# A change to a kernel

A Trainium2 kernel in raw Bass. Each change is traced through the code before it is run; then its result is given, and at the end why.

## The inputs

From the reference program:

~~~python
D_MODEL = 1024
BATCH = 1
SEQ = 256
DEPTH = 2
GRID_W = 64
CTX_LEN = 256
EPS = 1e-6
ROPE_THETA = 10000.0
Q_BLOCK = 128
D_MIX = D_MODEL
DA_HEADS = 4
DA_QK = 32
DA_V = 2 * DA_QK
DA_WIDTH = DA_HEADS * DA_V
DA_IN = 2 * DA_HEADS * 2 * DA_QK + DA_HEADS * DA_V
SSD_HEADS = 8
SSD_P = 64
SSD_INNER = SSD_HEADS * SSD_P
SSD_GROUPS = 2
SSD_STATE = 64
SSD_CONV = 3
SSD_CHUNK = 128
SSD_CONV_DIM = SSD_INNER + 2 * SSD_GROUPS * SSD_STATE
SSD_IN = SSD_INNER + SSD_CONV_DIM + 2 * SSD_HEADS
MLA_HEADS = 4
MLA_Q_RANK = 256
MLA_KV_RANK = 128
MLA_NOPE = 64
MLA_ROPE = 32
MLA_V = 64
MLA_WIDTH = MLA_HEADS * MLA_V
MLA_IN = MLA_Q_RANK + MLA_KV_RANK + MLA_ROPE
MLA_SCALE = (MLA_NOPE + MLA_ROPE) ** -0.5
IN_WIDTH = DA_IN + SSD_IN + MLA_IN
N_EXPERTS = 16
N_GROUPS = 4
TOP_K = 2
D_EXPERT = 512
kernel_name = 'hybrid_dit_diffattn_ssd_mla_moe'
~~~

The reference program's inputs, by name, type and shape:

~~~text
x: float32 [1, 256, 1024]
c: float32 [1, 1024]
ctx: float32 [1, 256, 1024]
c_ctx: float32 [1024]
norm_mix_g: float32 [2, 1024]
norm_ffn_g: float32 [2, 1024]
w_mod: float32 [2, 1024, 6144]
b_mod: float32 [2, 6144]
w_in: float32 [2, 1024, 2480]
w_out: float32 [2, 1024, 1024]
da_lambda: float32 [2, 4, 32]
da_subln_g: float32 [2, 64]
ssd_conv_w: float32 [2, 3, 768]
ssd_conv_b: float32 [2, 768]
ssd_dt_bias: float32 [2, 2, 8]
ssd_a_log: float32 [2, 2, 8]
ssd_d: float32 [2, 8]
ssd_norm_g: float32 [2, 512]
mla_q_norm_g: float32 [2, 256]
mla_kv_norm_g: float32 [2, 128]
mla_w_uq: float32 [2, 256, 384]
mla_w_ukv: float32 [2, 128, 512]
router_w: float32 [1024, 16]
router_bias: float32 [16]
exp_w_gate: float32 [2, 16, 1024, 512]
exp_w_up: float32 [2, 16, 1024, 512]
exp_w_down: float32 [2, 16, 512, 1024]
final_norm_g: float32 [1024]
~~~

## The kernel

This version passes the check below. Parts that the changes do not touch are left out, as marked.

~~~python
import math
from contextlib import ExitStack
import numpy as np
import concourse.bass as bass
from concourse import mybir
ALU = mybir.AluOpType
ACT = mybir.ActivationFunctionType
F32 = mybir.dt.float32
I32 = mybir.dt.int32
BF16 = mybir.dt.bfloat16
PARTS = 3
AX = mybir.AxisListType
P = 128
DM = 1024
KT = DM // P
NCTX, NLAT = 256, 256
T = NCTX + NLAT
TT = T // P
DEPTH = 2
GRID_W = 64
EPS = 1e-6
DA_H, DA_QK, DA_V = 4, 32, 64
SSD_H, SSD_P, SSD_N, SSD_INNER = 8, 64, 64, 512
QR, KVR = 256, 128
NOPE, ROPE = 64, 32
HD = NOPE + ROPE
IN_W = 2480
COL_QK, COL_V, COL_Z, COL_X, COL_BC, COL_DT = 0, 512, 768, 1280, 1792, 2048
NE, NG, DE = 16, 4, 512
DA_SCALE = DA_QK ** -0.5
MLA_SCALE = HD ** -0.5
V_BMOD, V_GMIX, V_GFFN, V_CONVW, V_CONVB, V_QG, V_KVG, V_SSDG, V_SUBG, V_FING, V_CCTX, V_C, NVEC = (
    0, 48, 56, 64, 82, 88, 90, 91, 95, 96, 104, 112, 120)
NVECS = (NVEC, V_FING)
V_GATE_MIX, V_GATE_FFN = 16, 40
B_DTB, B_ALOG, B_D, B_LAM, B_RB, NB = 0, 16, 32, 40, 168, 184
C_ID, C_MF, C_MB, C_ROT, C_COS, C_SIN, C_MROT, C_MCOS, C_MSIN, C_PE, C_PG, C_IOTA, C_TOK, NCONST = (
    0, 128, 256, 384, 512, 768, 1024, 1152, 1408, 1664, 1680, 1684, 1812, 1816)
RING = 4
SLOT = 4096
PER_EXPERT = 3
GROUP = 4
GATHERS = 4
MOD_BANK = 7
DEPTH_GROUPS = 3
MOD_PARTS = [(l, g, kk) for l in range(DEPTH) for g in range(DEPTH_GROUPS) for kk in range(5)]
LAG_OUT, LAG_NORM, LAG_TURN, LAG_PLACE = 7, 8, 9, 10
STEPS = NE // GROUP - 1
NOWHERE = 4096
def shape_constants():
# ... lines 51 to 61 left out
    rows = NLAT // GRID_W
    row = np.repeat(np.arange(rows), GRID_W).astype(np.float32)
    col = np.tile(np.arange(GRID_W), rows).astype(np.float32)
    nf = DA_QK // 4
    inv = np.float32(10000.0) ** (-np.arange(nf, dtype=np.float32) / np.float32(nf))
    ang = np.concatenate([row[:, None] * inv, col[:, None] * inv], axis=-1)
    cos, sin = np.cos(ang).T, np.sin(ang).T
    for m in range(P):
# ... lines 70 to 80 left out
def lam_init(layer):
    return 0.8 - 0.6 * math.exp(-0.3 * layer)
def attention_units(layer):
    return [(kind, t, hh, NCTX if P * t < NCTX else T)
            for t in range(0 if layer == 0 else NCTX // P, TT) for kind in ("da", "ml") for hh in range(DA_H)]
def state_steps(layer):
    return [(0, 0, 1), (1, 1, 0), (0, 1, 2), (1, 0, 3), (0, 2, 3), (1, 3, 2)]
def chunk_place(kind, n):
    if kind == 2:
        return PER_EXPERT * n + 4 if n < NE - 1 else PER_EXPERT * NE - 1
    return kind if n == 0 else PER_EXPERT * n - 1 + kind
CHUNK_AT = {chunk_place(kind, n): (kind, n) for kind in range(3) for n in range(NE)}
def head_part(s, lag):
    g, rest = divmod(s - lag, DA_H)
    return g if rest == 0 and g >= 0 else None
def z_after(layer, n):
    tiles = {1: 0, 3: 1, 5: 2} if layer == 0 else {1: 2, 3: 3}
    return tiles.get(n)
class Tally:
    def __init__(self, sem):
        self.sem, self.n = sem, 0
    def by(self, instruction):
        instruction.then_inc(self.sem, 1)
        self.n += 1
        return self.n
def hybrid_dit_kernel(nc, consts, x, c, ctx, c_ctx, norm_mix_g, norm_ffn_g, w_mod, b_mod, w_in, w_out, da_lambda,
                      da_subln_g, ssd_conv_w, ssd_conv_b, ssd_dt_bias, ssd_a_log, ssd_d, ssd_norm_g, mla_q_norm_g,
                      mla_kv_norm_g, mla_w_uq, mla_w_ukv, router_w, router_bias, exp_w_gate, exp_w_up, exp_w_down,
                      final_norm_g, out):
    with ExitStack() as stack:
        def sb(name, *shape, dtype=F32):
            return stack.enter_context(nc.sbuf_tensor(name, list(shape), dtype))
        sems = {}
        def S(name, layer=None):
            key = name if layer is None else f"{name}_{layer}"
            if key not in sems:
                sems[key] = stack.enter_context(nc.semaphore(key))
            return sems[key]
        FIRST_T = [0, 2]
# ... lines 120 to 132 left out
        gain = sb("gain", P, DEPTH, 2, KT, 2)
        wuq = sb("wuq", P, 2, DA_H * HD)
        wukv = sb("wukv", P, 512)
        rw = sb("rw", P, KT, NE)
        rstd = sb("rstd", P, T)
        small = sb("small", P, 64)
# ... lines 139 to 149 left out
        def take(n, where=None):
            a = at[0] if where is None else where
            if where is None:
                at[0] += n
            return arena[:, a:a + n]
# ... lines 155 to 194 left out
        hid_t = take(DE, moe_at + 9 * DM).rearrange("p (f s) -> p f s", s=P)
        counts_at = moe_at + 7 * DM + 512 + 192
        tri_bf, ones_bf = (take(P // 2, counts_at + 64 * i).bitcast(BF16) for i in range(2))
        chosen_bf = take(TT * NE // 2, counts_at + 128).bitcast(BF16).rearrange("p (t e) -> p t e", e=NE)
        u_tok = y_tok2
        vecrows = take(DEPTH * P, moe_at).rearrange("p (l n) -> p l n", l=DEPTH)
        tok = y_tok
        squares = take(KT * T, 0).rearrange("p (k t) -> p k t", t=T)
        u_rows = [nc.dram_tensor(f"u_rows{l}", (T - P * FIRST_T[l], DM), F32, kind="Internal").ap() for l in range(DEPTH)]
        y_rows = [nc.dram_tensor(f"y_rows{l}", (2 * T, DM), F32, kind="Internal").ap() for l in range(DEPTH)]
        ps = stack.enter_context(nc.psum_tensor("ps", [P, 8, 512], F32))
        chunks = []
        for g in range(3):
            chunks += [("mod", 0, g, k) for k in range(4)]
            if g == 0:
                chunks += [("in", 0, n, 0) for n in ("x", "bcv", "dtm", "qk", "z")]
        chunks += [("mod", 1, g, k) for g in range(3) for k in range(4)]
        chunks += [("out", 0, n, 0) for n in range(2)]
        moe_base = [len(chunks)]
        after = [("in", 1, n, 0) for n in ("x", "bcv", "dtm", "qk", "z")] + [("out", 1, n, 0) for n in range(2)]
        second = len(chunks) + NE * PER_EXPERT
        moe_base.append(second + len(after))
        ring_at = {k: i for i, k in enumerate(chunks)}
        ring_at.update({k: second + i for i, k in enumerate(after)})
        landed = [[S(f"ring_landed{s}", l) for s in range(RING)] for l in range(DEPTH)]
        def landed_sem(i):
            return landed[int(i >= second)][i % RING]
        pairs = [i for k, i in ring_at.items() if k[2] == "bcv"]
        def landed_count(i):
            start = second if i >= second else 0
            return 16 * sum(2 if j in pairs else 1 for j in range(start, i + 1) if j % RING == i % RING)
        IN_COLS = {"x": (COL_X, 512), "qk": (COL_QK, 512), "z": (COL_Z, 512), "dtm": (COL_DT, 432)}
        def first_column(layer, name, m):
            return P * FIRST_T[layer] if (name, m) in (("xbc", 5), ("lat", 0), ("lat", 1)) else 0
        def squares_of(name):
            return squares if name.endswith("ffn") else u
        NORMS = ["0mix", "0ffn", "1mix", "1ffn", "final"]
        eights = {n: 8 * i for i, n in enumerate(NORMS)}
        squares_base = dict(zip(NORMS, (0, 8, 16, 16 + TT - FIRST_T[0], 24 + TT - FIRST_T[0])))
        ready_base = dict(zip(NORMS, (0, 16, 32, 48, 56)))
        units0 = len(attention_units(0))
        def ut_count(layer, t, half):
            return 2 * (TT * layer + t - FIRST_T[layer]) + half
        entry = {}
        released = {}
        filled, evacuated = S("bank_filled"), S("bank_evacuated")
        vec_loads, bcast_loads = [], []
        for row, n, src in ((V_BMOD, 48, b_mod), (V_GMIX, 8, norm_mix_g), (V_GFFN, 8, norm_ffn_g),
                            (V_CONVW, 18, ssd_conv_w.rearrange("l a n -> l (a n)")), (V_CONVB, 6, ssd_conv_b),
                            (V_QG, 2, mla_q_norm_g), (V_KVG, 1, mla_kv_norm_g), (V_SSDG, 4, ssd_norm_g)):
            vec_loads.append((vecrows[row:row + n, :, :], src.rearrange("l (r p) -> r l p", p=P)))
        for a in range(2):
            vec_loads.append((vecrows[V_SUBG:V_SUBG + 1, :, 64 * a:64 * a + 64],
                              da_subln_g.rearrange("l (r p) -> r l p", r=1)))
        for row, src in ((V_FING, final_norm_g), (V_CCTX, c_ctx), (V_C, c[0])):
            vec_loads.append((vecrows[row:row + 8, 0, :], src.rearrange("(r p) -> r p", p=P)))
        for l in range(DEPTH):
            for at_b, n, src in ((B_DTB, 16, ssd_dt_bias[l].rearrange("a n -> (a n)")),
                                 (B_ALOG, 16, ssd_a_log[l].rearrange("a n -> (a n)")),
                                 (B_D, 8, ssd_d[l]), (B_LAM, 128, da_lambda[l].rearrange("a n -> (a n)")),
                                 (B_RB, 16, router_bias)):
                bcast_loads.append((bcast[:, l, at_b:at_b + n], src.partition_broadcast(P)))
        n_vec_dmas, n_bcast_dmas = len(vec_loads), len(bcast_loads) + 1
        block = stack.enter_context(nc.Block())
        def alone(engine):
            engine.sem_inc(S("carriers"), 1)
        @block.tensor
        def _(pe):
            def wait_chunk(key):
                i = ring_at[key]
                pe.wait_ge(landed_sem(i), landed_count(i))
                return ring[:, i % RING, :]
            def open_bank(name):
                i = len(entry)
                entry[name] = i
                if i >= 2:
                    pe.wait_ge(evacuated, i - 1)
                return ps[:, i % 2, :]
            def close_bank(last):
                last.then_inc(filled, 1)
            def read_back(name):
                pe.wait_ge(evacuated, entry[name] + 1)
            def tr(dst, src):
                n = src.shape[0]
                return nc.tensor.transpose(dst, src, ident[0:n, 0:n])
            def modulation(part):
                l, g, kk = part
                group = DEPTH_GROUPS * l + g
                bank = ps[:, MOD_BANK, :]
                if kk == 4:
                    pe.wait_ge(S("modrow_ready"), group + 1)
                    for s in range(4):
                        last = tr(bank[:, P * s:P * s + P], modrow[:, P * s:P * s + P])
                    last.then_inc(S("mod_turned"), 1)
                    return
                if kk == 0 and group:
                    pe.wait_ge(S("mod_placed"), group)
                w = wait_chunk(("mod", l, g, kk)).rearrange("p (k n) -> p k n", k=2)
                for k2 in range(2):
                    k = 2 * kk + k2
                    for j in range(4):
                        last = nc.tensor.matmul(bank[32 * j:32 * j + 32, :], cond[:, k, :],
                                                w[:, k2, 512 * j:512 * j + 512], start=(k == 0), stop=(k == 7),
# ... lines 298 to 300 left out
            def spare(n):
                for k in range(mod_done[0], min(mod_done[0] + n, len(MOD_PARTS))):
                    modulation(MOD_PARTS[k])
                mod_done[0] += n
            mod_done = [0]
            def mean_square(name, ready, src, n, c0):
                bank = open_bank(name)
                for k in range(n):
                    pe.wait_ge(ready[0], ready[1] + k + 1)
                    last = nc.tensor.matmul(bank[:, 0:T - c0], ones_mean[:, :], src[:, k, c0:T], start=(k == 0),
                                            stop=(k == n - 1))
                close_bank(last)
            def norm_mean(name, c0):
                pe.wait_ge(S("squares_summed"), NORMS.index(name) + 1)
                bank = open_bank(f"ms{name}")
                close_bank(nc.tensor.matmul(bank[:, 0:T - c0], ones_mean[:, :], rstd[:, c0:T], start=True, stop=True))
            def feature_major(name, w, n, c0, ready=None, width=P, row=0):
                bank = open_bank(name)
                for k in range(KT):
                    if ready is not None:
                        pe.wait_ge(S("u_ready"), ready + 2 * (k + 1))
                    last = nc.tensor.matmul(bank[row:row + width, 0:T - c0], w[:, k, n:n + width], u[:, k, c0:T],
                                            start=(k == 0), stop=(k == KT - 1))
                close_bank(last)
# ... lines 325 to 331 left out
            def in_chunk(l, n):
                width = 432 if n == "dtm" else 512
                w = wait_chunk(("in", l, n, 0))
                return w[:, 0:KT * width].rearrange("p (k n) -> p k n", n=width)
            def free_chunk(key, name):
                released[ring_at[key]] = (filled, entry[name] + 1)
            def project(l):
                first = FIRST_T[l]
                w = in_chunk(l, "x")
                for m in range(4):
                    feature_major(f"xbc{l}{m}", w, P * m, 0, ready_base[f"{l}mix"] if m == 0 else None)
                free_chunk(("in", l, "x", 0), f"xbc{l}3")
                w = in_chunk(l, "bcv")
                for m in range(2):
                    feature_major(f"xbc{l}{4 + m}", w, P * m, first_column(l, "xbc", 4 + m))
                for i in range(2):
                    token_major(f"v{l}{i}", w, 256, 256, [2 * i, 2 * i + 1])
                free_chunk(("in", l, "bcv", 0), f"v{l}1")
                w = in_chunk(l, "dtm")
                for m in range(3):
                    feature_major(f"lat{l}{m}", w, 16 + P * m, first_column(l, "lat", m))
                bank = open_bank(f"kr{l}")
                for k in range(KT):
                    for col, row in ((0, 0), (16 + QR + KVR, NOPE)):
                        last = nc.tensor.matmul(bank[row:row + ROPE, :], w[:, k, col:col + ROPE], u[:, k, :],
                                                start=(k == 0), stop=(k == KT - 1), tile_position=(0, row))
                close_bank(last)
                free_chunk(("in", l, "dtm", 0), f"kr{l}")
            def turn_steps(l):
                read_back(f"kr{l}")
                bank = open_bank(f"dt{l}")
                for t in range(TT):
                    last = tr(bank[:, 16 * t:16 * t + 16], rstd[0:16, P * t:P * t + P])
                close_bank(last)
            def project_qk(l, m):
                feature_major(f"qk{l}{m}", in_chunk(l, "qk"), P * m, 0 if m >= 2 or l == 0 else NCTX)
                if m == 3:
                    free_chunk(("in", l, "qk", 0), f"qk{l}3")
            def project_z(l, t):
                token_major(f"z{l}{t}", in_chunk(l, "z"), 0, 512, [t])
                if t == TT - 1:
                    free_chunk(("in", l, "z", 0), f"z{l}{TT - 1}")
            def latents_mean(l):
                c0 = P * FIRST_T[l]
                mean_square(f"cqms{l}", (S("latent_sq"), 3 * l), latent_sq, 2, c0)
                mean_square(f"ckvms{l}", (S("latent_sq"), 3 * l + 2), latent_sq[:, 2:3, :], 1, 0)
            def latents_up(l):
                c0 = P * FIRST_T[l]
                pe.wait_ge(S("wu_landed"), 32 * (l + 1))
                pe.wait_ge(S("latent_normed"), 3 * l + 3)
                for hh in range(DA_H):
                    bank = open_bank(f"qm{l}{hh}")
                    for m in range(2):
                        last = nc.tensor.matmul(bank[0:HD, 0:T - c0], wuq[:, m, HD * hh:HD * hh + HD],
                                                latent[:, m, c0:T], start=(m == 0), stop=(m == 1))
                    close_bank(last)
                for hh in range(DA_H):
                    bank = open_bank(f"km{l}{hh}")
                    close_bank(nc.tensor.matmul(bank[0:NOPE, :], wukv[:, P * hh:P * hh + NOPE], latent[:, 2, :],
                                                start=True, stop=True))
                wv = wukv[:, :].rearrange("p (h n) -> p h n", n=P)[:, :, NOPE:P]
                for i in range(2):
                    bank = open_bank(f"vm{l}{i}")
                    for j in range(2):
                        t = 2 * i + j
                        last = nc.tensor.matmul(bank[:, 256 * j:256 * j + 256].rearrange("p (h n) -> p h n", h=4),
                                                latent[:, 2, P * t:P * t + P], wv,
                                                start=True, stop=True)
                    close_bank(last)
            def rotate(l):
                for m in range(4):
                    if m == 2 and l == 0:
                        project_z(l, TT - 1)
                    read_back(f"qk{l}{m}")
                    bank = open_bank(f"qkrot{l}{m}")
                    close_bank(nc.tensor.matmul(bank[:, 0:NLAT], cst[:, C_ROT:C_ROT + P], qk[:, m, NCTX:T],
                                                start=True, stop=True))
                for hh in range(DA_H):
                    read_back(f"qm{l}{hh}")
                    bank = open_bank(f"qmrot{l}{hh}")
                    close_bank(nc.tensor.matmul(bank[0:HD, 0:NLAT], cst[0:HD, C_MROT:C_MROT + HD],
                                                qm[0:HD, hh, NCTX:T], start=True, stop=True))
                    spare(1)
                read_back(f"kr{l}")
                bank = open_bank(f"krrot{l}")
                close_bank(nc.tensor.matmul(bank[NOPE:HD, 0:NLAT],
                                            cst[NOPE:HD, C_ROT + NOPE:C_ROT + HD], km[NOPE:HD, 0, NCTX:T],
                                            start=True, stop=True))
                spare(1)
            def scan_start(l):
                pe.wait_ge(S("xbc_ready"), 6 * l + 6)
                for t in range(TT):
                    bank = open_bank(f"xs{l}{t}")
                    for m in range(4):
                        last = tr(bank[:, P * m:P * m + P], xbc[:, m, P * t:P * t + P])
                    close_bank(last)
# ... lines 428 to 486 left out
            def y_transposes(l, t, count):
                pe.wait_ge(S("y_normed", l), count)
                bank = open_bank(f"yT{l}{t}")
                for m in range(4):
                    last = tr(bank[:, P * m:P * m + P], y_acc[:, P * m:P * m + P])
                close_bank(last)
# ... lines 493 to 563 left out
            def router(l):
                c0 = P * FIRST_T[l]
                bank = open_bank(f"logits_t{l}")
                for k in range(KT):
                    pe.wait_ge(S("u_ready"), ready_base[f"{l}ffn"] + (2 if l == 0 else 1) * (k + 1))
                    last = nc.tensor.matmul(bank[0:NE, 0:T - c0], rw[:, k, :], u[:, k, c0:T], start=(k == 0),
                                            stop=(k == KT - 1))
                close_bank(last)
# ... lines 572 to 650 left out
                    def turn_hidden(q, n):
                        pe.wait_ge(S("hid_ready", l), p * NE + q * GROUP + (n + 1))
                        for f in range(4):
                            last = tr(ps[:, 5, P * f:P * f + P], hid[:, P * f:P * f + P])
                        last.then_inc(S("hid_turned", l), 1)
# ... lines 656 to 677 left out
            def add_experts(l):
                for i, t in enumerate(range(FIRST_T[l], TT)):
                    pe.wait_ge(S("y_combined", l), i + 1)
                    for half in range(2):
                        bank = open_bank(f"y{l}{t}{half}")
                        for m in range(4):
                            k = 4 * half + m
                            last = tr(bank[:, P * m:P * m + P], y_tok[:, t, P * k:P * k + P])
                        close_bank(last)
            pe.wait_ge(S("const_landed"), 16 * (1 + n_vec_dmas))
            pe.wait_ge(S("ones_ready"), 2)
            bank = open_bank("vecs")
            for l in range(DEPTH):
                last = tr(bank[:, P * l:P * l + NVECS[l]], vecrows[0:NVECS[l], l, :])
            close_bank(last)
            for t in range(TT):
# ... lines 694 to 737 left out
        def _(dve):
            step = Tally(S("vector_step"))
            read = Tally(evacuated)
            def link(ins):
                dve.wait_ge(step.sem, step.by(ins))
            def claim(name):
                assert read.n == entry[name], (name, read.n, entry[name])
                dve.wait_ge(filled, read.n + 1)
                return ps[:, read.n % 2, :]
            def emptied(ins):
                read.by(ins)
            def own_read():
                dve.wait_ge(read.sem, read.n)
# ... lines 751 to 772 left out
            def spare(n):
                for k in range(mod_done[0], min(mod_done[0] + n, len(MOD_PARTS))):
                    modulation(MOD_PARTS[k])
                mod_done[0] += n
# ... lines 777 to 787 left out
            def norm(name, c0):
                bank = claim(f"ms{name}")
                emptied(ts(rstd[:, c0:T], bank[:, 0:T - c0], EPS, None, ALU.add))
                if name == "0mix":
                    spare(5)
                dve.wait_ge(S("rstd_ready"), NORMS.index(name) + 1)
                for k in range(KT):
                    tt(u[:, k, c0:T], h[:, k, c0:T], rstd[:, c0:T], ALU.mult).then_inc(S("u_scaled"), 1)
# ... lines 796 to 814 left out
            def take_steps(l):
                bank = claim(f"dt{l}")[:, 0:64].rearrange("p (t d h) -> p d t h", t=TT, d=2)
                emptied(tt(sc[:, 0, :].rearrange("p (d t h) -> p d t h", d=2, t=TT), bank,
                           bcast[:, l, B_DTB:B_DTB + 16].rearrange("p (d h) -> p d h", d=2).unsqueeze(2)
                           .to_broadcast([P, 2, TT, SSD_H]), ALU.add))
            def take_qk(l, m):
                c0 = 0 if m >= 2 or l == 0 else NCTX
                emptied(v.tensor_copy(qk[:, m, c0:T], claim(f"qk{l}{m}")[:, 0:T - c0]))
            def take_z(l, t):
                emptied(v.tensor_copy(z[:, t, :], claim(f"z{l}{t}")))
            def latents_mean(l):
                c0 = P * FIRST_T[l]
                bank = claim(f"cqms{l}")
                emptied(ts(r_lat[:, 0, c0:T], bank[:, 0:T - c0], DM / QR, EPS, ALU.mult, ALU.add))
                bank = claim(f"ckvms{l}")
                emptied(ts(r_lat[:, 1, :], bank, DM / KVR, EPS, ALU.mult, ALU.add))
# ... lines 831 to 838 left out
            def latents_up(l):
                c0 = P * FIRST_T[l]
                for hh in range(DA_H):
                    emptied(v.tensor_copy(qm[0:HD, hh, c0:T], claim(f"qm{l}{hh}")[0:HD, 0:T - c0]))
                for hh in range(DA_H):
                    emptied(v.tensor_copy(km[0:NOPE, hh, :], claim(f"km{l}{hh}")[0:NOPE, :]))
                for i in range(2):
                    emptied(v.tensor_copy(v_ml[:, 2 * i:2 * i + 2, :],
                                          claim(f"vm{l}{i}").rearrange("p (t n) -> p t n", n=256)))
            def rope(dst, bank, cos, sin, r):
                emptied(tt(rope_tmp[r, :], bank[r, 0:NLAT], sin[r, :], ALU.mult))
                link(tt(dst, dst, cos[r, :], ALU.mult))
                own_read()
                link(tt(dst, dst, rope_tmp[r, :], ALU.add))
            def rotate(l):
                cos, sin = cst[:, C_COS:C_COS + NLAT], cst[:, C_SIN:C_SIN + NLAT]
# ... lines 855 to 866 left out
            def steps_start(l):
                stt(sc[:, 1, :], sc[:, 0, :], -1.0, sc[:, 0, :], ALU.mult, ALU.max).then_inc(S("dt_abs"), 1)
            def steps_one(l):
                dve.wait_ge(S("dt_exp"), 2 * l + 1)
                ts(sc[:, 3, :], sc[:, 2, :], 1.0, None, ALU.add).then_inc(S("dt_u"), 1)
# ... lines 872 to 918 left out
            def scan_tiles(l):
                first = FIRST_T[l]
                for i, t in enumerate(range(first, TT)):
# ... lines 922 to 942 left out
                    dve.wait_ge(S("y_summed", l), i + 1)
                    for d, dst in ((1, y_two), (0, y_acc)):
                        last = tt(dst.rearrange("p (g h n) -> p g h n", g=2, h=4),
                                  ps[:, 5:7, 256 * d:256 * d + 256].rearrange("p g (h n) -> p g h n", h=4),
                                  sc[:, 3, 32 * d + 8 * t:32 * d + 8 * t + 8].rearrange("p (g h) -> p g h", g=2)
# ... lines 948 to 957 left out
            def y_norm(l, t):
                i = t - FIRST_T[l]
                dve.wait_ge(S("y_gated", l), i + 1)
                dve.wait_ge(S("y_squared", l), i + 1)
                ts(y_acc, y_acc, small[:, 0:1], None, ALU.mult).then_inc(S("y_normed", l), 1)
            def y_turned(l, t):
                bank = claim(f"yT{l}{t}")
                for m in range(4):
                    last = ts(u[:, 2 + m, P * t:P * t + P], bank[:, P * m:P * m + P],
                              vec[:, l, V_SSDG + m:V_SSDG + m + 1], None, ALU.mult)
                emptied(last)
# ... lines 969 to 1072 left out
                def g4(ap):
                    return ap.rearrange("p t (g e) -> p t g e", g=NG)
# ... lines 1075 to 1141 left out
            def experts(l):
                tiles = range(FIRST_T[l], TT)
                nt = len(tiles)
                iota = cst[:, C_IOTA:C_IOTA + P]
                dve.wait_ge(S("passes_ready"), l + 1)
                dve.sem_inc(S("y_scaled", l), 1)
                n_more = v.value_load(passes[0:1, l:l + 1], min_val=0, max_val=TT - 1)
                with dve.Fori(0, n_more + 1) as p:
                    dve.wait_ge(S("scatters_ended", l), p * (NE + 1) + 1)
                    alone(dve)
                    with dve.Fori(0, NE // GROUP) as q:
                        for j in range(GROUP):
                            for i, t in enumerate(tiles):
                                ts(onehot[:, j * nt + i, :], iota, pos[:, t, bass.ds(q * GROUP + j, 1)], None,
                                   ALU.is_equal).then_inc(S("onehot_ready", l), 1)
                        dve.wait_ge(S("lists_summed", l), p * (NE // GROUP) + q + 1)
                        sums = small[:, 48:48 + 3 * GROUP].rearrange("p (j c) -> p j c", c=3)
                        v.tensor_reduce(sums, ps[:, 4, 0:3 * PARTS * GROUP].rearrange(
                            "p (j s c) -> p j c s", s=PARTS, c=3), AX.X, ALU.add).then_inc(S("parts_summed", l), 1)
                        dve.wait_ge(S("parts_summed", l), p * (NE // GROUP) + q + 1)
                        here = bass.ds(q * GROUP, GROUP)
                        ts(row_in[:, here], sums[:, :, 0], float(NOWHERE), None, ALU.add)
                        ts(row_out[:, here], sums[:, :, 1], float(NOWHERE), None, ALU.add)
                        v.tensor_copy(gate_list[:, here], sums[:, :, 2]).then_inc(S("lists_ready", l), 1)
                    ts(pos[:, FIRST_T[l]:TT, :], pos[:, FIRST_T[l]:TT, :], -float(P), None,
                       ALU.add).then_inc(S("pos_moved", l), 1)
                    dve.wait_ge(S("pos_moved", l), p + 1)
                    def hidden(q, n):
                        dve.wait_ge(S("silu_done", l), p * NE + q * GROUP + (n + 1))
                        dve.wait_ge(S("up_done", l), p * NE + q * GROUP + (n + 1))
                        tt(hid, silu_g, ps[:, 2 * (n % 2) + 1, :], ALU.mult).then_inc(S("hid_ready", l), 1)
                    def scale(q, n):
                        dve.wait_ge(S("down_done", l), p * NE + q * GROUP + (n + 1))
                        dve.wait_ge(S("scatters_ended", l), p * (NE + 1) + q * GROUP + (n + 1))
                        ts(y_slots[:, n % 2, :].rearrange("p (b n) -> p b n", b=2), ps[:, 6:8, :],
                           gate_list[:, bass.ds(q * GROUP + n, 1)], None, ALU.mult).then_inc(S("y_scaled", l), 1)
                    hidden(0, 0)
                    with dve.Fori(0, STEPS) as q:
                        for n in range(GROUP):
                            hidden(q, n + 1)
                            scale(q, n)
                    for n in range(STEPS * GROUP, NE - 1):
                        hidden(0, n + 1)
                        scale(0, n)
                    scale(0, NE - 1)
# ... lines 1187 to 1197 left out
            link(v.reciprocal(small[:, 32:48], small[:, 32:48]))
            tt(cond[:, :, 0:2].rearrange("p k c -> p c k"), vec[:, 0, V_CCTX:V_CCTX + 16].rearrange(
                "p (c k) -> p c k", c=2), small[:, 32:48].rearrange("p (c k) -> p c k", c=2),
               ALU.mult).then_inc(S("cond_ready"), 1)
# ... lines 1202 to 1205 left out
            for k in range(KT):
                add_square("0mix", 0, k)
            dve.wait_ge(S("bcast_landed"), 16 * n_bcast_dmas)
            for l in range(DEPTH):
                norm(f"{l}mix", 0)
# ... lines 1211 to 1239 left out
        def _(act):
            a = nc.scalar.activation
            step = Tally(S("scalar_step"))
            def link(ins):
                act.wait_ge(step.sem, step.by(ins))
            def wait_evac(name):
                act.wait_ge(evacuated, entry[name] + 1)
            def rsqrt(dst, src, sem, scale=1.0, bias=0.0):
                link(a(dst, src, ACT.Ln, scale=scale, bias=bias))
                a(dst, dst, ACT.Exp, scale=-0.5).then_inc(sem, 1)
            def norm(name, c0, source, gains, shifts):
                if name in ("1mix", "final"):
                    for t in range(TT if name == "1mix" else NLAT // P):
                        t = t if name == "1mix" else NCTX // P + t
                        wait_evac(f"{source}{t}1")
                        cols = slice(P * t, P * t + P)
                        a(u[:, :, cols], h[:, :, cols], ACT.Square).then_inc(S("squares"), 1)
                for k in range(KT if name not in ("1mix", "final") else 0):
                    wait_evac("h31" if source is None else f"{source}{k}")
                    a(squares_of(name)[:, k, c0:T], h[:, k, c0:T], ACT.Square).then_inc(S("squares"), 1)
                wait_evac(f"ms{name}")
                rsqrt(rstd[:, c0:T], rstd[:, c0:T], S("rstd_ready"))
                if gains is not None:
                    act.wait_ge(S("gain_ready"), gains[0])
                for k in range(KT):
                    act.wait_ge(S("u_scaled"), eights[name] + k + 1)
                    if gains is None:
                        a(u[:, k, c0:T], u[:, k, c0:T], ACT.Identity,
                          scale=vec[:, 0, V_FING + k:V_FING + k + 1]).then_inc(S("u_ready"), 1)
                    else:
                        for s in range(c0 // NCTX, 2):
                            cols = u[:, k, NCTX * s:NCTX * s + NCTX]
                            a(cols, cols, ACT.Identity, scale=gains[1][:, k, s:s + 1],
                              bias=shifts[:, k, s:s + 1]).then_inc(S("u_ready"), 1)
# ... lines 1274 to 1288 left out
            def latents_mean(l):
                c0 = P * FIRST_T[l]
                wait_evac(f"cqms{l}")
                rsqrt(r_lat[:, 0, c0:T], r_lat[:, 0, c0:T], S("r_lat_ready"))
                wait_evac(f"ckvms{l}")
                rsqrt(r_lat[:, 1, :], r_lat[:, 1, :], S("r_lat_ready"))
            def steps(l):
                act.wait_ge(S("dt_abs"), l + 1)
                a(sc[:, 2, :], sc[:, 1, :], ACT.Exp, scale=-1.0).then_inc(S("dt_exp"), 1)
                link(a(sc[:, 7, 0:16], bcast[:, l, B_ALOG:B_ALOG + 16], ACT.Exp))
                act.wait_ge(S("dt_u"), l + 1)
                a(sc[:, 6, :], sc[:, 3, :], ACT.Ln).then_inc(S("dt_exp"), 1)
# ... lines 1301 to 1345 left out
            def experts(l):
                f = FIRST_T[l]
                wait_evac(f"logits{l}")
                lg, aff = rt[:, 0, f:TT, :], rt[:, 1, f:TT, :]
                a(aff, lg, ACT.Exp, scale=-1.0).then_inc(S("logits_exp"), 1)
                for t in range(f, TT):
                    for half in range(2):
                        act.wait_ge(S("ut_turned"), ut_count(l, t, half) + 1)
                        nc.scalar.copy(u_tok[:, t, 512 * half:512 * half + 512],
                                       ps[:, 2 + half, :]).then_inc(S("ut_taken"), 1)
                    if t == TT - 1:
                        break
                    act.wait_ge(S("ut_taken"), ut_count(l, t, 1) + 1)
                    act.dma_start(u_rows[l][P * (t - f):P * (t - f) + P, :], u_tok[:, t, :]).then_inc(
                        S("u_stored", l), 16)
                act.wait_ge(S("passes_ready"), l + 1)
                n_more = nc.scalar.value_load(passes[0:1, l:l + 1], min_val=0, max_val=TT - 1)
                with act.Fori(0, n_more + 1) as p:
                    def copy_x(q, n, half):
                        act.wait_ge(S("x_turned", l), p * (2 * NE) + q * (2 * GROUP) + (2 * n + half + 1))
                        nc.scalar.copy(x_t[:, n % 2, 4 * half:4 * half + 4, :],
                                       ps[:, 4, :].rearrange("p (k s) -> p k s", s=P)).then_inc(S("x_t_ready", l), 1)
                    def silu(q, n):
                        act.wait_ge(S("gate_done", l), p * NE + q * GROUP + (n + 1))
                        a(silu_g, ps[:, 2 * (n % 2), :], ACT.Silu).then_inc(S("silu_done", l), 1)
                    def copy_hidden(q, n):
                        act.wait_ge(S("hid_turned", l), p * NE + q * GROUP + (n + 1))
                        nc.scalar.copy(hid_t, ps[:, 5, :].rearrange("p (f s) -> p f s", s=P)).then_inc(
                            S("hid_t_ready", l), 1)
                    def step(q, n):
                        silu(q, n + 1)
                        if n + 2 < NE:
                            copy_x(q, n + 2, 0)
                            copy_x(q, n + 2, 1)
                        copy_hidden(q, n + 1)
                    copy_x(0, 0, 0)
                    copy_x(0, 0, 1)
                    silu(0, 0)
                    copy_x(0, 1, 0)
                    copy_x(0, 1, 1)
                    copy_hidden(0, 0)
                    with act.Fori(0, STEPS) as q:
                        for n in range(GROUP):
                            step(q, n)
                    for n in range(STEPS * GROUP, NE - 1):
                        step(0, n)
                act.wait_ge(S("all_scattered", l), 1)
                for t in range(f, TT):
                    for k, dst in enumerate((y_tok, y_tok2)):
                        act.dma_start(dst[:, t, :], y_rows[l][T * k + P * t:T * k + P * t + P, :]).then_inc(
                            S(f"y_back{t}", l), 16)
            act.dma_start(cst[:, :], consts).then_inc(S("const_landed"), 16)
            for dst, src in vec_loads:
                act.dma_start(dst, src).then_inc(S("const_landed"), 16)
            def load_up(l):
                act.dma_start(wuq[:, :, :], mla_w_uq[l].rearrange("(k p) n -> p k n", p=P)).then_inc(S("wu_landed"), 16)
                act.dma_start(wukv[:, :], mla_w_ukv[l]).then_inc(S("wu_landed"), 16)
            wait_evac("vecs")
            a(small[:, 32:48], vec[:, 0, V_CCTX:V_CCTX + 16], ACT.Exp, scale=-1.0).then_inc(S("cond_exp"), 1)
            for dst, src in bcast_loads:
                act.dma_start(dst, src).then_inc(S("bcast_landed"), 16)
            act.dma_start(rw[:, :, :], router_w.rearrange("(k p) e -> p k e", p=P)).then_inc(S("bcast_landed"), 16)
            load_up(0)
            gain_count = {(0, 0): 1, (0, 1): 2, (1, 0): 3, (1, 1): 4}
            for l in range(DEPTH):
                norm(f"{l}mix", 0, None if l == 0 else "y0", (gain_count[(l, 0)], gain[:, l, 0]), mod[:, l, 0:8, :])
                project(l)
                steps(l)
                latents_mean(l)
                scan(l)
                attention(l)
                if l == 0:
                    load_up(1)
                norm(f"{l}ffn", P * FIRST_T[l], f"mix{l}", (gain_count[(l, 1)], gain[:, l, 1]), mod[:, l, 24:32, :])
                experts(l)
            norm("final", NCTX, "y1", None, None)
        @block.gpsimd
        def _(pool):
            g = nc.gpsimd
            def hb(ap):
                return ap.unsqueeze(2).to_broadcast([P, SSD_H, SSD_P])
            def xs(t):
                return xbc[:, 0:4, P * t:P * t + P].rearrange("p m (a n) -> p m a n", a=2)
            def xb(ap):
                return ap.rearrange("p (m a) -> p m a", a=2).unsqueeze(3).to_broadcast([P, 4, 2, SSD_P])
            def experts(l):
                pool.sem_inc(S("scatters_ended", l), 1)
                pool.wait_ge(S("ut_taken"), ut_count(l, TT - 1, 1) + 1)
                g.dma_start(u_rows[l][P * (TT - 1 - FIRST_T[l]):P * (TT - FIRST_T[l]), :],
                            u_tok[:, TT - 1, :]).then_inc(S("scattered", l), 16)
                pool.wait_ge(S("passes_ready"), l + 1)
                n_more = g.value_load(passes[0:1, l:l + 1], min_val=0, max_val=TT - 1)
                pool.wait_ge(S("u_stored", l), 16 * (TT - FIRST_T[l] - 1))
                pool.wait_ge(S("scattered", l), 16)
                with pool.Fori(0, n_more + 1) as p:
                    def gather(q, n):
                        pool.wait_ge(S("lists_ready", l), p * (NE // GROUP) + q + (n // GROUP + 1))
                        if n >= GATHERS:
                            pool.wait_ge(S("x_turned", l), p * (2 * NE) + q * (2 * GROUP) + 2 * (n - GATHERS + 1))
                        alone(pool)
                        k = n % GROUP
                        g.tensor_copy(row_in_now[:, k:k + 1], row_in[:, bass.ds(q * GROUP + n, 1)]).then_inc(
                            S("row_in_copied", l), 1)
                        pool.wait_ge(S("row_in_copied", l), p * NE + q * GROUP + (n + 1))
                        alone(pool)
                        g.indirect_dma_start(x_slots[:, n % GATHERS, :], None, u_rows[l],
                                             bass.IndirectOffsetOnAxis(ap=row_in_now[:, k:k + 1], axis=0),
                                             bounds_check=P * (TT - FIRST_T[l]) - 1, oob_is_err=False).then_inc(
                            S(f"gathered{n % GATHERS}", l), 16)
                    def scatter(q, n):
                        pool.wait_ge(S("y_scaled", l), p * NE + q * GROUP + (n + 2))
                        alone(pool)
                        k = n % GROUP
                        g.tensor_copy(row_out_now[:, k:k + 1], row_out[:, bass.ds(q * GROUP + n, 1)]).then_inc(
                            S("row_out_copied", l), 1)
                        pool.wait_ge(S("row_out_copied", l), p * NE + q * GROUP + (n + 1))
                        pool.wait_ge(S("scattered", l), p * (16 * NE) + q * (16 * GROUP) + 16 * (n + 1))
                        pool.sem_inc(S("scatters_ended", l), 1)
                        g.indirect_dma_start(y_rows[l], bass.IndirectOffsetOnAxis(ap=row_out_now[:, k:k + 1], axis=0),
                                             y_slots[:, n % 2, :], None, bounds_check=2 * T - 1,
                                             oob_is_err=False).then_inc(S("scattered", l), 16)
                    for n in range(GATHERS):
                        gather(0, n)
                    with pool.Fori(0, STEPS) as q:
                        for n in range(GROUP):
                            gather(q, n + GATHERS)
                            scatter(q, n)
                    for n in range(STEPS * GROUP, NE):
                        if n + GATHERS < NE:
                            gather(0, n + GATHERS)
                        scatter(0, n)
                    pool.wait_ge(S("scattered", l), p * (16 * NE) + 16 * (NE + 1))
                    pool.sem_inc(S("scatters_ended", l), 1)
                pool.sem_inc(S("all_scattered", l), 1)
                for t in range(FIRST_T[l], TT):
                    pool.wait_ge(S(f"y_back{t}", l), 32)
                    g.tensor_tensor(y_tok[:, t, :], y_tok[:, t, :], y_tok2[:, t, :], ALU.add).then_inc(
                        S("y_combined", l), 1)
            for l in range(DEPTH):
                first = FIRST_T[l]
                pool.wait_ge(S("to_end_ready"), l + 1)
                for n, (d, t, _) in enumerate(state_steps(l)):
                    if n >= 2:
                        pool.wait_ge(filled, entry[f"state{l}{n - 2}"] + 1)
                    g.tensor_tensor(xdt[:, n % 2, :].rearrange("p (m a n) -> p m a n", m=4, a=2), xs(t),
                                    xb(sc[:, 5, 32 * d + 8 * t:32 * d + 8 * t + 8]), ALU.mult).then_inc(
                        S("xde_ready", l), 1)
                for i, t in enumerate(range(first, TT)):
                    for d in range(2):
                        if i:
                            pool.wait_ge(S("y_summed", l), i)
                        g.tensor_tensor(ew[:, d, :, :], tri[d].unsqueeze(1).to_broadcast([P, SSD_H, P]),
                                        sc[:, 2, 32 * d + 8 * t:32 * d + 8 * t + 8].unsqueeze(2).to_broadcast(
                                            [P, SSD_H, P]), ALU.mult).then_inc(S("rows_built", l), 1)
                    for d in range(2):
                        if i == 0:
                            pool.wait_ge(filled, entry[f"state{l}{len(state_steps(l)) - 1}"] + 1)
                        last = g.tensor_tensor(xdt[:, d, :].rearrange("p (m a n) -> p m a n", m=4, a=2), xs(t),
                                               xb(sc[:, 1, 32 * d + 8 * t:32 * d + 8 * t + 8]), ALU.mult)
                    if i:
                        pool.wait_ge(S("y_gated", l), i)
                    g.tensor_tensor(y_skip.rearrange("p (m a n) -> p m a n", m=4, a=2), xs(t),
                                    xb(bcast[:, l, B_D:B_D + 8]), ALU.mult).then_inc(S("skip_ready", l), 1)
                    pool.wait_ge(evacuated, entry[f"cb{l}{t}1"] + 1)
                    for d in range(2):
                        pool.wait_ge(S("decay_exp", l), 2 * i + d + 1)
                        for gg in range(2):
                            part = ew[:, d, 4 * gg:4 * gg + 4, :]
                            last = g.tensor_tensor(part, part, gm[:, d, gg, :].unsqueeze(1).to_broadcast([P, 4, P]),
                                                   ALU.mult)
                        last.then_inc(S("w_ready", l), 1)
                experts(l)
        @block.sync
        def _(sp):
            def chunk_source(key):
                kind, l, n, k = key
                if kind == "mod":
                    return [(2 * 2048, w_mod[l].rearrange("(k p) n -> p k n", p=P)[:, 2 * k:2 * k + 2,
                                                                                 2048 * n:2048 * n + 2048], 0, 2048)]
                w = w_in[l].rearrange("(k p) n -> p k n", p=P)
                if kind == "out":
                    return [(SLOT, w_out[l].rearrange("(k p) n -> p k n", p=P)[:, :, 512 * n:512 * n + 512], 0, 512)]
                if n == "bcv":
                    return [(SLOT, w[:, :, COL_BC:COL_BC + 256], 0, 512), (SLOT, w[:, :, COL_V:COL_V + 256], 256, 512)]
                col, width = IN_COLS[n]
                return [(KT * width, w[:, :, col:col + width], 0, width)]
            def load(i, key):
                if i >= RING:
                    sp.wait_ge(*released[i - RING])
                for total, src, a, row in chunk_source(key):
                    dst = ring[:, i % RING, 0:total].rearrange("p (k n) -> p k n", n=row)[:, :, a:a + src.shape[2]]
                    sp.dma_start(dst, src).then_inc(landed_sem(i), 16)
            def experts(l):
                base = moe_base[l]
                gate = exp_w_gate[l].rearrange("e (k p) n -> p e k n", p=P)
                up = exp_w_up[l].rearrange("e (k p) n -> p e k n", p=P)
                down = exp_w_down[l].rearrange("e (f p) n -> p e f n", p=P)
                readers = [S("gate_done", l), S("up_done", l), S("down_done", l)]
                per = GROUP * PER_EXPERT
                total = NE * PER_EXPERT
                def send(c, q):
                    kind, n = CHUNK_AT[c % total]
                    src, width = ((gate, DE), (up, DE), (down, DM))[kind]
                    slot = (base + c) % RING
                    sp.dma_start(ring[:, slot, :].rearrange("p (o k n) -> p o k n", o=1, n=width),
                                 src[:, bass.ds(q * GROUP + n, 1), :, :]).then_inc(landed[l][slot], 16)
                def wait_reader(c, p, q):
                    kind, n = CHUNK_AT[c - RING]
                    sp.wait_ge(readers[kind], p * NE + q * GROUP + (n + 1))
                for c in range(RING):
                    sp.wait_ge(*released[base + c - RING])
                    send(c, 0)
                def one_pass(p):
                    first = RING + 2
                    for c in range(RING, first):
                        wait_reader(c, p, 0)
                        send(c, 0)
                    with sp.Fori(0, STEPS) as q:
                        for c in range(first, first + per):
                            wait_reader(c, p, q)
                            send(c, q)
                    for c in range(first + STEPS * per, total):
                        wait_reader(c, p, 0)
                        send(c, 0)
                sp.wait_ge(S("passes_ready"), l + 1)
                n_more = nc.sync.value_load(passes[0:1, l:l + 1], min_val=0, max_val=TT - 1)
                with sp.If(n_more > 0):
                    with sp.Fori(0, n_more) as p:
                        one_pass(p)
                        for c in range(total, total + RING):
                            wait_reader(c, p, 0)
                            send(c, 0)
                one_pass(n_more)
                for c in range(total - RING, total):
                    kind, n = CHUNK_AT[c]
                    released[base + c] = (readers[kind], n_more * NE + (n + 1))
            for t in range(TT):
                tokens = (ctx if t < 2 else x).rearrange("b (t p) n -> p (b t) n", p=P)
                sp.dma_start(tok[:, t, :], tokens[:, t % 2, :]).then_inc(S("tokens_landed", t), 16)
            sp.wait_ge(S("const_landed"), 16 * (1 + n_vec_dmas))
            for i, key in enumerate(chunks):
                load(i, key)
            experts(0)
            for i, key in enumerate(after):
                load(second + i, key)
            experts(1)
            for t in (2, 3):
                for half in range(2):
                    sp.wait_ge(evacuated, entry[f"out{t}{half}"] + 1)
                    sp.dma_start(out.rearrange("b (t p) n -> p (b t) n", p=P)[:, t - 2, 512 * half:512 * half + 512],
                                 tok[:, t, 512 * half:512 * half + 512]).then_inc(S("out_stored"), 16)
            sp.wait_ge(S("out_stored"), 64)
_INS = ["x", "c", "ctx", "c_ctx", "norm_mix_g", "norm_ffn_g", "w_mod", "b_mod", "w_in", "w_out", "da_lambda",
        "da_subln_g", "ssd_conv_w", "ssd_conv_b", "ssd_dt_bias", "ssd_a_log", "ssd_d", "ssd_norm_g", "mla_q_norm_g",
        "mla_kv_norm_g", "mla_w_uq", "mla_w_ukv", "router_w", "router_bias", "exp_w_gate", "exp_w_up", "exp_w_down",
        "final_norm_g"]
def kernel(**inputs):
    import concourse.bacc as bacc
    from concourse.bass_utils import run_bass_kernel_spmd as run
    nc = bacc.Bacc("TRN2", target_bir_lowering=False, num_devices=1)
    arrays = {"in_constants": shape_constants()}
    args = [nc.dram_tensor("in_constants", (P, NCONST), F32, kind="ExternalInput").ap()]
    for name in _INS:
        a = np.ascontiguousarray(inputs[name])
        arrays[f"in_{name}"] = a
        args.append(nc.dram_tensor(f"in_{name}", a.shape, mybir.dt.from_np(a.dtype), kind="ExternalInput").ap())
    args.append(nc.dram_tensor("out_0", (1, NLAT, DM), F32, kind="ExternalOutput").ap())
    hybrid_dit_kernel(nc, *args)
    r = run(nc, [arrays], core_ids=[0])
    return r.results[0]["out_0"]
~~~

## The check

Each version is built for the chip and then run in the instruction-level simulator with its race detector on. The run must end, and the outputs must be finite and agree with the reference within bounds. A version can fail by a data race, a semaphore race, a deadlock, NaN or inf, wrong values, a read of memory that it has not written, or a refusal by the build. The simulator fills memory that was never written with NaN and refuses most reads of bytes that still belong to an earlier tile.

## Change 1, to the kernel above

~~~diff
--- before.py
+++ after.py
@@ -239,6 +239,8 @@
         released = {}
         filled, evacuated = S("bank_filled"), S("bank_evacuated")
         vec_loads, bcast_loads = [], []
+        for row, src in ((V_C, c[0]), (V_CCTX, c_ctx), (V_FING, final_norm_g)):
+            vec_loads.append((vecrows[row:row + 8, 0, :], src.rearrange("(r p) -> r p", p=P)))
         for row, n, src in ((V_BMOD, 48, b_mod), (V_GMIX, 8, norm_mix_g), (V_GFFN, 8, norm_ffn_g),
                             (V_CONVW, 18, ssd_conv_w.rearrange("l a n -> l (a n)")), (V_CONVB, 6, ssd_conv_b),
                             (V_QG, 2, mla_q_norm_g), (V_KVG, 1, mla_kv_norm_g), (V_SSDG, 4, ssd_norm_g)):
@@ -246,8 +248,6 @@
         for a in range(2):
             vec_loads.append((vecrows[V_SUBG:V_SUBG + 1, :, 64 * a:64 * a + 64],
                               da_subln_g.rearrange("l (r p) -> r l p", r=1)))
-        for row, src in ((V_FING, final_norm_g), (V_CCTX, c_ctx), (V_C, c[0])):
-            vec_loads.append((vecrows[row:row + 8, 0, :], src.rearrange("(r p) -> r p", p=P)))
         for l in range(DEPTH):
             for at_b, n, src in ((B_DTB, 16, ssd_dt_bias[l].rearrange("a n -> (a n)")),
                                  (B_ALOG, 16, ssd_a_log[l].rearrange("a n -> (a n)")),
@@ -377,7 +377,7 @@
                 mean_square(f"ckvms{l}", (S("latent_sq"), 3 * l + 2), latent_sq[:, 2:3, :], 1, 0)
             def latents_up(l):
                 c0 = P * FIRST_T[l]
-                pe.wait_ge(S("wu_landed"), 32 * (l + 1))
+                pe.wait_ge(S("wu_landed", l), 32)
                 pe.wait_ge(S("latent_normed"), 3 * l + 3)
                 for hh in range(DA_H):
                     bank = open_bank(f"qm{l}{hh}")
@@ -1398,14 +1398,10 @@
             for dst, src in vec_loads:
                 act.dma_start(dst, src).then_inc(S("const_landed"), 16)
             def load_up(l):
-                act.dma_start(wuq[:, :, :], mla_w_uq[l].rearrange("(k p) n -> p k n", p=P)).then_inc(S("wu_landed"), 16)
-                act.dma_start(wukv[:, :], mla_w_ukv[l]).then_inc(S("wu_landed"), 16)
+                act.dma_start(wuq[:, :, :], mla_w_uq[l].rearrange("(k p) n -> p k n", p=P)).then_inc(S("wu_landed", l), 16)
+                act.dma_start(wukv[:, :], mla_w_ukv[l]).then_inc(S("wu_landed", l), 16)
             wait_evac("vecs")
             a(small[:, 32:48], vec[:, 0, V_CCTX:V_CCTX + 16], ACT.Exp, scale=-1.0).then_inc(S("cond_exp"), 1)
-            for dst, src in bcast_loads:
-                act.dma_start(dst, src).then_inc(S("bcast_landed"), 16)
-            act.dma_start(rw[:, :, :], router_w.rearrange("(k p) e -> p k e", p=P)).then_inc(S("bcast_landed"), 16)
-            load_up(0)
             gain_count = {(0, 0): 1, (0, 1): 2, (1, 0): 3, (1, 1): 4}
             for l in range(DEPTH):
                 norm(f"{l}mix", 0, None if l == 0 else "y0", (gain_count[(l, 0)], gain[:, l, 0]), mod[:, l, 0:8, :])
@@ -1481,6 +1477,11 @@
                     pool.wait_ge(S(f"y_back{t}", l), 32)
                     g.tensor_tensor(y_tok[:, t, :], y_tok[:, t, :], y_tok2[:, t, :], ALU.add).then_inc(
                         S("y_combined", l), 1)
+            for dst, src in bcast_loads:
+                g.dma_start(dst, src).then_inc(S("bcast_landed"), 16)
+            g.dma_start(wuq[:, :, :], mla_w_uq[0].rearrange("(k p) n -> p k n", p=P)).then_inc(S("wu_landed", 0), 16)
+            g.dma_start(wukv[:, :], mla_w_ukv[0]).then_inc(S("wu_landed"), 16)
+            g.dma_start(rw[:, :, :], router_w.rearrange("(k p) e -> p k e", p=P)).then_inc(S("bcast_landed"), 16)
             for l in range(DEPTH):
                 first = FIRST_T[l]
                 pool.wait_ge(S("to_end_ready"), l + 1)
@@ -1582,7 +1583,6 @@
             for t in range(TT):
                 tokens = (ctx if t < 2 else x).rearrange("b (t p) n -> p (b t) n", p=P)
                 sp.dma_start(tok[:, t, :], tokens[:, t % 2, :]).then_inc(S("tokens_landed", t), 16)
-            sp.wait_ge(S("const_landed"), 16 * (1 + n_vec_dmas))
             for i, key in enumerate(chunks):
                 load(i, key)
             experts(0)
~~~

### Trace

1. The hunks, in order.
- Hunk 1 puts the loads of `vecrows` rows V_C, V_CCTX, V_FING at the head of `vec_loads`.
- Hunk 2 removes the same three from the tail.
- Hunk 3: PE `latents_up` now waits `pe.wait_ge(S("wu_landed", l), 32)` instead of `S("wu_landed")` at `32 * (l + 1)`.
- Hunk 4: ACT `load_up(l)` increments `S("wu_landed", l)`. The ACT issue of `bcast_loads`, the `rw` load and `load_up(0)` are removed.
- Hunk 5: Pool issues `bcast_loads`, then `wuq`, `wukv` and `rw`, before its layer loop. `wuq` increments `S("wu_landed", 0)`, `wukv` increments `S("wu_landed")`, `rw` increments `S("bcast_landed")`.
- Hunk 6 removes `sp.wait_ge(S("const_landed"), 16 * (1 + n_vec_dmas))` before the ring loads on SP.

2. Hunks 1 and 2: does the count or a destination change? The sources are `c[0]`, `c_ctx`, `final_norm_g`; the rows are 112..119, 104..111 and 96..103 of layer 0. They are disjoint from rows 0..95 that the others write. The number of entries is 8 + 2 + 3 = 13 before and after, so `n_vec_dmas` = 13. PE waits `S("const_landed")` for 16 * 14 = 224, the full total of 14 DMAs on that semaphore, so only the complete set meets it. The order of issue carries nothing. Closed by `pe.wait_ge(S("const_landed"), 16 * (1 + n_vec_dmas))`.

3. Hunk 6: what did the SP wait order? The loads after it go to `ring[:, i % RING, :]`. `const_landed` covers `cst` and `vecrows`. `vecrows` is taken at `moe_at` in the arena, and `ring` is declared in lines left out. If `ring` were overlaid on the arena, the wait would have ordered the ring loads after the loads of `vecrows`, but not after PE's reads of it; the printed code indexes it as `ring[:, i % RING, :]`, with a slot of 4096 floats, and uses it during the experts while the arena past `moe_at` is also in use, so the two likely do not share bytes there. In the experts phase x slots, `hid_t` and `y_slots` live alongside ring data. Elsewhere each ring load from i = 4 on waits on `released[i - RING]`. Chunks 0..3 are the first loads into untouched slots, and the tokens went into `tok` (`y_tok`), which is read by PE under `tokens_landed`. No consumer on SP relies on the removed wait. The wait looks like a pacing device; nothing printed makes it an ordering edge for memory.

4. Hunk 5, `bcast_loads` on Pool: is the count kept? For each of 2 layers there are 5 entries, so `len(bcast_loads)` = 10 and `n_bcast_dmas` = 11. Pool issues 10 + `rw` = 11 increments of 16, total 176. DVE waits `16 * n_bcast_dmas` = 176, the whole total. That count is met only by all of them.
Were the destinations `bcast`, `rw`, `wuq`, `wukv` free at the start? `wuq`, `wukv`, `rw` are their own `sb` tensors, and `bcast` is first read after the DVE wait. Before, ACT issued these after `wait_evac("vecs")`; now they may land earlier. Nothing earlier in the printed code writes them. The declaration of `bcast` is left out, so only that much can be said.

5. Readers of `bcast` on other engines: ACT `steps` reads `bcast[:, l, B_ALOG:...]` after `act.wait_ge(S("dt_abs"), l + 1)`, which DVE increments after its `bcast_landed` wait. Pool reads `B_D` after `to_end_ready`. PE reads `rw` in `router` behind `u_ready`, and ACT increments that only after `u_scaled` from DVE, itself after the wait on all 11. The order reaches every reader.

6. Are these DMAs legal on Pool? They are plain F32 copies HBM to SBUF with no transpose. The DMA page of the Trainium skill has simple loads issued from GpSimd as SWDGE on the same 16 engines. `src.partition_broadcast(P)` repeats a source, which that page allows. They are issued before any wait on Pool, so nothing blocks them.

7. Semaphore names for the `wu` loads. `S(name, layer)` forms the key by `key = name if layer is None else f"{name}_{layer}"`. So `S("wu_landed", 0)` is `wu_landed_0`, `S("wu_landed", 1)` is `wu_landed_1`, and `S("wu_landed")` is a third semaphore, `wu_landed`. Creating it is legal: the key is missing and gets entered.
The increments on `wu_landed_0`: the Pool `wuq` DMA gives 16. The Pool `wukv` DMA is `.then_inc(S("wu_landed"), 16)`, which goes to `wu_landed`. The only other increment under that family is in `load_up(l)`; the calls left are `if l == 0: load_up(1)`, with l = 1, so `wu_landed_1` gets 16 + 16 = 32. `load_up(0)` was deleted by hunk 4.

8. Can PE then pass `latents_up(0)`? It waits `wu_landed_0` >= 32. The total that ever arrives is 16. Is there a path where a left-out line adds to it? The uses of `wu_landed` printed in the passing code are the PE wait and `load_up`, whose 32 per layer matched the wait of `32 * (l + 1)` exactly: 32 after layer 0, 64 after layer 1. If an unseen line added to the old semaphore, it would have incremented under the old unlayered name, not `wu_landed_0`, which did not exist before the change. The diff shows every changed line, so no unseen line increments `wu_landed_0`. The count stops at 16 and PE waits for ever.

9. Is `latents_up(0)` reached, and does anything fail sooner? The call is in the left-out main part of PE, but DVE `latents_up` claims banks `qm{l}{hh}`, and `entry` is filled only as PE opens them in the same function, so it must be called with l = 0. PE stalls there. DVE then waits `filled` for `qm00`, ACT and Pool wait on later work (`to_end_ready` or its successors), and SP stops at a `released` wait. Every engine ends in a wait.
Before that point, does a race arise from the early loads? The DMAs have fresh destinations, and the unread `wu_landed` count of 16 is met by no wait, which is harmless. PE never reads `wukv` without the wait, since the wait precedes it, so no race on it appears.

10. Remaining place: layer 1, `load_up(1)` on ACT rewrites `wuq`, `wukv` after `attention(0)`. That is after the PE readers as before, and 32 on `wu_landed_1` would satisfy the layer 1 wait. It is never reached.

11. Weighing: the certain fault is the split of the layer 0 load over `wu_landed_0` (16) and `wu_landed` (16), against `pe.wait_ge(S("wu_landed", l), 32)`. It does not depend on the schedule. The removed SP wait on `const_landed` is a lesser doubt, resting on where `ring` lies. The forecast is that PE blocks in the first `latents_up` and the run ends as a deadlock.

Verdict before the run: it deadlocks (chance of passing: 2 in 100).

### Result

The version deadlocked.

~~~text
DeadlockException: Deadlock detected!
simulate(): machine quiescent with 41 timeline(s) still parked — deadlock:
  core 0 I-374: parked on SemWait { wait: SyncWait { sync_type: semaphore, id: 125, ant_name: Some("wu_landed_0"), wait_mode: sem_ge_imm, wait_value: Some(32), wait_reg: None }, receive_overhead_ns: 12 }
  core 0 I-3751: parked on SemWait { wait: SyncWait { sync_type: semaphore, id: 108, ant_name: Some("bank_filled"), wait_mode: sem_ge_imm, wait_value: Some(36), wait_reg: None }, receive_overhead_ns: 7 }
  core 0 I-6032: parked on SemWait { wait: SyncWait { sync_type: semaphore, id: 109, ant_name: Some("bank_evacuated"), wait_mode: sem_ge_imm, wait_value: Some(57), wait_reg: None }, receive_overhead_ns: 8 }
[cut]
~~~

## Trying a fix

Steps 7 and 8 found this fault. The message, cut after three timelines, parks I-374 on `wu_landed_0` at 32, and only 16 ever arrive. The Pool `wukv` load must add its 16 to `S("wu_landed", 0)`; no other printed `wu_landed` use lacks a layer.

~~~diff
--- before.py
+++ after.py
@@ -1481,5 +1481,5 @@
                 g.dma_start(dst, src).then_inc(S("bcast_landed"), 16)
             g.dma_start(wuq[:, :, :], mla_w_uq[0].rearrange("(k p) n -> p k n", p=P)).then_inc(S("wu_landed", 0), 16)
-            g.dma_start(wukv[:, :], mla_w_ukv[0]).then_inc(S("wu_landed"), 16)
+            g.dma_start(wukv[:, :], mla_w_ukv[0]).then_inc(S("wu_landed", 0), 16)
             g.dma_start(rw[:, :, :], router_w.rearrange("(k p) e -> p k e", p=P)).then_inc(S("bcast_landed"), 16)
             for l in range(DEPTH):
~~~

Both layer 0 loads now count on `wu_landed_0`, so 16 + 16 meets the wait for 32 only when `wuq` and `wukv` have both landed. The layer 1 pair keeps its own semaphore and total of 32. No memory is added and one semaphore goes away. The remaining risk is a fault beyond `latents_up(0)` that the deadlock hid, such as the order of `load_up(1)` after the Pool loads; PE's wait and the later attention appear to order it. Chance of passing: 93 in 100.

The patched version passed the check.

The run confirms that the patched count meets PE's layer 0 wait and that no second fault lay behind it in the simulator; the patched version was not run on a chip. The patch cures the fault, adds no order beyond what the change intended, and gives up no part of it. The new order of `vec_loads`, the loads on Pool and the removed SP wait passed together; no run tested each hunk alone.

## Why change 1 failed

A wait is met only by increments of that same semaphore, and `key = name if layer is None else f"{name}_{layer}"` makes a name without a layer a separate one. That rule comes from the code. Before the change, `load_up(0)` issued both loads on one shared semaphore. The Trainium skill's debugging page lists an unsatisfiable semaphore wait as a cause of a hang, so a chip would hang too (not run).

The trace in hindsight. The forecast before the first run was right, and steps 7 and 8 decided it. Recounted: 13 + 1 = 14 DMAs give 224; 10 + 1 = 11 give 176; both agree with the waits. Step 3 inferred that `ring` and the arena are separate; their declarations are left out. Step 5 relied on left-out lines for where DVE calls `steps_start`, which increments `dt_abs`, and for what precedes `to_end_ready`. Step 9's `qm00` as the bank in the `bank_filled` 36 wait is likely, since the opening order is partly left out. The patched version also lacks the SP wait and keeps the Pool loads, which settles the doubts on steps 3 and 5 for the simulator only.

To carry over. When a semaphore is split into several, or its increments move to another engine, check that every increment uses the key that its wait names, and sum the increments per key against each wait.
